# A change to a kernel

A Trainium2 kernel in Tile. Each change is traced through the code before it is run; then its result is given, and at the end why.

## The inputs

From the reference program:

~~~python
D_MODEL = 2048
BATCH = 1
SEQ = 512
DEPTH = 1
CHUNK = 64
PLE_DIM = 256
DN_HEADS = 16
DN_HEAD_DIM = 128
DN_WIDTH = DN_HEADS * DN_HEAD_DIM
SHORT_CONV = 4
CONV_CH = D_MODEL
CONV_KERNEL = 31
N_BRANCHES = 2
EPS = 1e-6
IN_SIZES = (3 * DN_WIDTH,
            DN_WIDTH,
            DN_HEADS,
            DN_HEADS,
            2 * CONV_CH,
            CONV_CH,
            N_BRANCHES * D_MODEL)
IN_COLS = sum(IN_SIZES)
kernel_name = "hybrid_gdn_conformer_streaming_block"
_drawn_inputs = setup_inputs
def setup_inputs(seed: int = 0) -> dict:
    key = jax.random.key(seed)
    ks = jax.random.split(key, 24)
    f32 = jnp.float32
    nrm = lambda k, shape, s: jax.random.normal(k, shape, f32) * s
    gain = lambda k, shape: 1.0 + 0.05 * jax.random.normal(k, shape, f32)
    dt = jnp.exp(jax.random.uniform(ks[7], (DEPTH, DN_HEADS), f32, np.log(1e-3), np.log(1e-1)))
    return {
        "x": nrm(ks[0], (BATCH, SEQ, D_MODEL), 1.0),
        "p": nrm(ks[1], (DEPTH, BATCH, SEQ, PLE_DIM), 1.0),
        "g_pre": gain(ks[2], (DEPTH, D_MODEL)),
        "w_in": nrm(ks[3], (DEPTH, D_MODEL, IN_COLS), D_MODEL ** -0.5),
        "b_gate": nrm(ks[4], (DEPTH, N_BRANCHES * D_MODEL), 0.02),
        "w_conv_qkv": nrm(ks[5], (DEPTH, SHORT_CONV, 3 * DN_WIDTH), SHORT_CONV ** -0.5),
        "a_log": jnp.log(jax.random.uniform(ks[6], (DEPTH, DN_HEADS), f32, 1.0, 16.0)),
        "dt_bias": dt + jnp.log(-jnp.expm1(-dt)),
        "g_dn_out": gain(ks[8], (DEPTH, DN_HEAD_DIM)),
        "w_dw": nrm(ks[9], (DEPTH, CONV_KERNEL, CONV_CH), CONV_KERNEL ** -0.5),
        "b_dw": nrm(ks[10], (DEPTH, CONV_CH), 0.02),
        "ln_g": gain(ks[11], (DEPTH, CONV_CH)),
        "ln_b": nrm(ks[12], (DEPTH, CONV_CH), 0.02),
        "w_br_a": nrm(ks[13], (DEPTH, DN_WIDTH, D_MODEL), DN_WIDTH ** -0.5),
        "w_br_b": nrm(ks[14], (DEPTH, CONV_CH, D_MODEL), CONV_CH ** -0.5),
        "w_out": nrm(ks[15], (DEPTH, D_MODEL, D_MODEL), D_MODEL ** -0.5),
        "g_post": gain(ks[16], (DEPTH, D_MODEL)),
        "w_ple_gate": nrm(ks[17], (DEPTH, D_MODEL, D_MODEL), D_MODEL ** -0.5),
        "w_ple_proj": nrm(ks[18], (DEPTH, PLE_DIM, D_MODEL), PLE_DIM ** -0.5),
        "g_ple": gain(ks[19], (DEPTH, D_MODEL)),
    }
def setup_inputs(seed=0):
    import zlib
    import numpy as np
    out = dict(_drawn_inputs(seed))
    spreads = {}
    factors = {'b_gate': 8.0, 'b_dw': 4.292, 'ln_g': 3.024, 'ln_b': 8.0}
    for name, (base, spread) in spreads.items():
        noise = np.random.default_rng([zlib.crc32(name.encode()), seed]).standard_normal(out[name].shape)
        drawn = base * np.exp(spread * noise) if base else spread * noise
        out[name] = __import__('jax').numpy.asarray(drawn.astype(out[name].dtype))
    for name, factor in factors.items():
        out[name] = (out[name] * factor).astype(out[name].dtype)
    return out
~~~

## The kernel

This version passes the check below. Parts that the changes do not touch are left out, as marked.

~~~python
from collections import deque
from contextlib import ExitStack
import numpy as np
import concourse.bass as bass
import concourse.tile as tile
from concourse import mybir
F32 = mybir.dt.float32
F32R = mybir.dt.float32r
AF = mybir.ActivationFunctionType
ALU = mybir.AluOpType
AX = mybir.AxisListType.X
P = 128
T = 512
NTT = T // P
D = 2048
NK = D // P
NH = 16
CHUNK = 64
EPS = 1e-6
PLE = 256
TAPS = 31
LOP = 23
# ... lines 23 to 28 stand in the diff
GLU_TILE0 = 65
ZB_TILE0 = 97
V_GPRE = 0
V_CONV = V_GPRE + NK
V_DW = V_CONV + QKV_TILES * 4
V_BDW = V_DW + NK * TAPS
V_LNG = V_BDW + NK
V_LNB = V_LNG + NK
V_GDN = V_LNB + NK
# ... lines 38 to 69 left out
def _body(ctx, tc, A, out):
    nc = tc.nc
    PSUM = bass.MemoryType.PSUM
    mm = nc.tensor.matmul
    const = ctx.enter_context(tc.tile_pool(name="const", bufs=1, side="right"))
    rawp = ctx.enter_context(tc.tile_pool(name="rawp", bufs=3, side="right"))
    ring = ctx.enter_context(tc.tile_pool(name="ring", bufs=4))
    hpool = ctx.enter_context(tc.tile_pool(name="hpool", bufs=32))
    slots = ctx.enter_context(tc.tile_pool(name="slots", bufs=21, side="right"))
    small = ctx.enter_context(tc.tile_pool(name="small", bufs=2, side="right"))
    dram = ctx.enter_context(tc.tile_pool(name="dram", bufs=1, space=bass.MemoryType.DRAM))
# ... lines 81 to 84 left out
    nc.gpsimd.memset(half_c, 0.5)
    mhalf_c = const.tile([P, 8], F32, name="mhalf_c")
    nc.gpsimd.memset(mhalf_c, -0.5)
    pin = tc.keep_in_program_order
    def cc(col, n=P):
        return cst[:, col:col + n]
    def vv(col, n=1):
# ... lines 92 to 98 stand in the diff
        src = prep_src.popleft()
        raw = rawp.tile([P, 1024], F32, tag="raw", name="raw", bufs=3)
        nc.sync.dma_start(raw, src)
        for q in range(2):
            rq = raw[:, q * T:(q + 1) * T]
            w = ring.tile([P, 1024], F32R, tag="w", name="w")
# ... lines 105 to 110 stand in the diff
    def next_piece():
        while len(prepped) < 3 and prep_src:
            prep()
        return prepped.popleft()
    jobs = deque()
    active = []
    def spawn(gen, period, key=None):
        active.append([gen, period, period, key])
    def tick():
        for a in list(active):
            a[2] -= 1
            if a[2] <= 0:
                steps = next(a[0], "end")
                if steps == "end":
                    active.remove(a)
                else:
                    a[2] = steps or a[1]
    def finish(key=None):
        while any(key is None or a[3] == key for a in active):
            for a in list(active):
                if (key is None or a[3] == key) and next(a[0], "end") == "end":
                    active.remove(a)
    def run_jobs():
        while jobs:
            jobs.popleft()()
    gps = ctx.enter_context(tc.tile_pool(name="gps", bufs=2, space=PSUM, side="right"))
    def w_in_tile(t):
        return A["w_in"][t]
    def gemm_cm(src, rhs, evac):
        if src is not None:
            prep_src.extend([src[0], src[1]])
        def job():
            ps = gps.tile([P, T], F32, tag="g", name="g")
            for qt in range(4):
                hi, lo = next_piece()
                for kk in range(4):
                    k = qt * 4 + kk
                    rh, rl = rhs[k]
                    wh = hi[:, kk * P:(kk + 1) * P]
                    wl = lo[:, kk * P:(kk + 1) * P]
                    mm(ps, wh, rh, start=(k == 0), stop=False)
                    tick()
                    mm(ps, wh, rl, start=False, stop=False)
                    tick()
                    mm(ps, wl, rh, start=False, stop=(k == NK - 1))
                    tick()
            evac(ps)
        jobs.append(job)
    hT = []
    pe_dram = dram.tile([4, NTT, P, T], F32, name="pe_dram")
    def embed_in():
        pT = []
        for k in range(2):
            pr = slots.tile([P, T], F32, tag="s", name="pr")
            nc.scalar.dma_start(pr, A["pT"][k])
            ph = slots.tile([P, T], F32R, tag="s", name="ph")
            nc.scalar.copy(ph, pr)
            pl = slots.tile([P, T], F32R, tag="s", name="pl")
            nc.vector.tensor_tensor(pl, pr, ph.bitcast(F32), ALU.subtract)
            pT.append((ph, pl))
        return pT
    def embed(j, pT, xps):
        ps = [xps.tile([P, T], F32, tag="xp", name="e_ps") for _ in range(NTT)]
        for k in range(2):
            wh, wl = prepped.popleft()
            lh, ll = pT[k]
            for tt in range(NTT):
                b = slice(tt * P, (tt + 1) * P)
                mm(ps[tt], lh[:, b], wh, start=k == 0, stop=False)
                mm(ps[tt], lh[:, b], wl, start=False, stop=False)
                mm(ps[tt], ll[:, b], wh, start=False, stop=k == 1)
        for tt in range(NTT):
# ... lines 183 to 186 left out
    def load_x():
        with tc.tile_pool(name="xin", bufs=1) as xin, tc.tile_pool(name="xps", bufs=6, space=PSUM) as xps:
# ... lines 189 to 229 left out
    g_dram = dram.tile([2, NTT, 4, P, T], F32, name="g_dram")
    zb_dram = dram.tile([NK, P, T], F32, name="zb_dram")
    def zb_tile(i, src=True):
        def f(ps):
            t = slots.tile([P, T], F32, tag="s", name="zb")
            nc.scalar.activation(t, ps, AF.Silu)
            nc.sync.dma_start(zb_dram[i], t)
# ... lines 237 to 239 left out
    LO, HI = slice(0, 256), slice(256, 512)
    B11, B12, B22, B21 = range(4)
    OPND = {"P1": "A11", "Q5": "S1", "P7": "S3", "P6": "S2", "P3": "S4", "P2": "A12", "Q4": "A22"}
    def stepper(gen, n=1):
        def f(k=None):
            for _ in range(n):
                next(gen, None)
        return f
    def z_phase():
# ... lines 249 to 252 left out
        S = {n: [None] * 4 for n in ("S1", "S2", "S3", "S4")}
# ... lines 254 to 261 left out
        def form():
            for k2 in range(4):
# ... lines 264 to 268 left out
                s1 = slots.tile([P, T], F32, tag="s", name="zsf")
                s3_ = slots.tile([P, T], F32, tag="s", name="zsf")
                both = [(2 * k2 + n, slice(n * 256, n * 256 + 256)) for n in range(2)]
# ... lines 272 to 304 left out
            raw = rawp.tile([P, 1024], F32, tag="raw", name="raw", bufs=3)
# ... lines 306 to 346 left out
        def run(products, side=None):
            ps = {pr: [zps.tile([P, T], F32, tag="z", name="zp") for _ in range(2)] for pr in products}
            for q in range(4):
                for pr in products:
                    for n in range(2):
                        wh, wl = piece()
                        for t in range(2):
                            lh, ll = opnd(OPND[pr], 2 * q + n, t)
                            mm(ps[pr][t], lh, wh, start=q + n == 0, stop=False)
                            mm(ps[pr][t], ll, wh, start=False, stop=False)
                            mm(ps[pr][t], lh, wl, start=False, stop=q == 3 and n == 1)
                    if side:
                        side()
            return ps
        def unit_s(name):
            return slots.tile([P, T], F32, tag="s", name=name)
# ... lines 363 to 378 left out
        gen = form()
# ... lines 380 to 386 left out
        for grp, jp in [(g, n) for g in WZ for n in range(2)]:
            rows = None if grp == "z" else bias_rows(grp, jp)
            ps = run(("P1", "Q5"), stepper(gen, 2))
            s1, s5 = [], []
# ... lines 391 to 399 left out
            u2 = [unit_s("zu") for _ in range(2)]
# ... lines 401 to 419 left out
    def ba_job():
        ps = gps.tile([P, T], F32, tag="g", name="g")
        for qt in range(4):
            hi, lo = next_piece()
            both = hi_lo[id(hi)]
# ... lines 425 to 439 left out
    hd = heads_ctx.enter_context(tc.tile_pool(name="hd", bufs=2))
    wps = heads_ctx.enter_context(tc.tile_pool(name="wps", bufs=2, space=PSUM))
    sps = heads_ctx.enter_context(tc.tile_pool(name="sps", bufs=4, space=PSUM))
    hp1 = heads_ctx.enter_context(tc.tile_pool(name="hp1", bufs=1))
# ... lines 444 to 453 left out
    VP = hp1.tile([P, 8, 2, 64], F32, name="VP")
# ... lines 455 to 461 left out
    def beta_decay(ps):
# ... lines 463 to 466 left out
        for tt in range(NTT):
# ... lines 468 to 536 left out
        blk = hp1.tile([P, P], F32R, name="blk")
# ... lines 538 to 543 left out
        for gi in range(NH // 2):
# ... lines 545 to 552 left out
            pr = wps.tile([P, T], F32, tag="w", name="r_ps")
# ... lines 554 to 556 left out
            ed = hd.tile([P, 2, NTT, 64], F32, tag="W", name="E_mk", bufs=1)
# ... lines 558 to 571 left out
        nc.scalar.activation(y, ps, AF.Copy, scale=vv(w0 + 3))
# ... lines 573 to 577 left out
        def f(ps):
            y = conv4(ps, 16 + h)
            kc = hd.tile([P, T], F32, tag="kc", name="kc", bufs=2)
            nc.scalar.activation(kc, y, AF.Silu)
            kq = hd.tile([P, NTT, 4, 64], F32, tag="kq", name="kq", bufs=4)
            nc.gpsimd.tensor_copy(kq[:, :, 0::3, :], kc.rearrange("p (t x i) -> p t x i", x=2, i=64))
            hstate[h].update(kc=kc, kq=kq)
        return f
    def evac_q(h):
        def f(ps):
            y = conv4(ps, h)
            nc.scalar.activation(hstate[h]["kq"][:, :, 1:3, :], y.rearrange("p (t x i) -> p t x i", x=2, i=64), AF.Silu)
        return f
    def evac_v(h):
        def f(ps):
            y = conv4(ps, 32 + h)
            vc = hd.tile([P, T], F32, tag="vc", name="vc", bufs=2)
            nc.scalar.activation(vc, y, AF.Silu)
            hstate[h].update(vc=vc)
        return f
    def head_scan(g, hh, G):
# ... lines 599 to 605 left out
        S = None
        for c in range(8):
# ... lines 608 to 623 left out
            if c < 7:
# ... lines 625 to 628 left out
                S2 = hd.tile([P, P], F32, tag="S", name="S", bufs=4)
# ... lines 630 to 633 left out
                S = S2
# ... lines 635 to 641 left out
        for tt in range(NTT):
# ... lines 643 to 650 left out
        for tt in range(NTT):
# ... lines 652 to 655 left out
        for tt in range(NTT):
# ... lines 657 to 663 left out
    def group(g):
# ... lines 665 to 671 left out
        W = hd.tile([P, 8, 2, 64], F32, tag="W", name="W", bufs=1)
# ... lines 673 to 762 left out
        for qd in (0, 2, 1, 3):
            r = slice(32 * qd, 32 * qd + 32)
            b, par = 32 * (qd % 2), qd // 2
            dst = VP[r, :, par, b:b + 32]
# ... lines 767 to 770 left out
        py = wps.tile([P, 8, 32], F32, tag="w", name="py")
# ... lines 772 to 807 left out
    u_t = [None] * NK
# ... lines 809 to 813 left out
    waiting = deque()
# ... lines 815 to 817 left out
        def f(ps):
            sg = cpool[0].tile([P, T], F32, tag=cpool[1], name="sg")
            nc.scalar.activation(sg, ps, AF.Sigmoid)
            sg_t[i] = sg
        return f
    def filtered(i, y):
        if not acc:
            acc.append(y)
# ... lines 826 to 828 left out
    def near(held=True):
        if not waiting or len(taken) == NK:
# ... lines 831 to 833 left out
        if ups and held:
            up = ups.tile([P, T], F32, tag="u", name="up")
            nc.scalar.copy(up, u)
# ... lines 837 to 842 left out
    def convs():
        ready = last = None
        while scanning[0] < NH // 2 - 1:
            yield 4
        while len(done) < NK:
            ready = ready or near()
            if not ready:
                if last and len(taken) == NK:
# ... lines 851 to 866 left out
    def side_convs():
        for _ in range(SIDE):
            while not waiting:
# ... lines 870 to 872 left out
            for s in range(1, TAPS):
                pr = s2.tile([P, T], F32, tag="s2", name="pr")
                nc.scalar.activation(pr[:, s:], u[:, 0:T - s], AF.Copy, scale=vv(w0 + TAPS - 1 - s))
                pin(nc.gpsimd.tensor_tensor(y[:, s:], y[:, s:], pr[:, s:], ALU.add))
# ... lines 877 to 879 left out
    def evac_glu_a(i):
        def f(ps):
            sg = sg_t.pop(i)
            nc.vector.tensor_tensor(sg, ps, sg, ALU.mult)
            waiting.append((i, sg))
        return f
    def glu_b(i):
        gemm_cm(w_in_tile(GLU_TILE0 + 16 + i), hT, evac_glu_b(i))
    def glu_a(i):
        gemm_cm(w_in_tile(GLU_TILE0 + i), hT, evac_glu_a(i))
    def glu_pair(i):
        glu_b(i)
        glu_a(i)
# ... lines 893 to 924 stand in the diff
        for h in pair:
            gemm_cm(w_in_tile(16 + h), hT, evac_k(h))
            gemm_cm(w_in_tile(h), hT, evac_q(h))
# ... lines 928 to 934 stand in the diff
    mixed = [[None] * 4 for _ in range(NTT)]
    gate_b = [[None] * 4 for _ in range(NTT)]
    jobs.append(lambda: spawn(convs(), CP, "convs"))
    for i in range(2, 5):
        glu_pair(i)
    run_jobs()
    finish("heads")
    heads_ctx.close()
    s2_ctx = ExitStack()
    lop = s2_ctx.enter_context(tc.tile_pool(name="lop", bufs=LOP))
    s2 = s2_ctx.enter_context(tc.tile_pool(name="s2", bufs=40 - LOP))
    yps = s2_ctx.enter_context(tc.tile_pool(name="yps", bufs=4, space=PSUM))
    ups = s2_ctx.enter_context(tc.tile_pool(name="ups", bufs=2, space=PSUM))
    cpool[:] = [s2, "s2"]
    low_part[0] = nc.gpsimd
    def low(n, name, dt=F32R):
        return lop.tile([P, T], dt, tag="lop", name=name) if n < LOP else s2.tile([P, T], dt, tag="s2", name=name)
    oT = []
    def split_oa():
        for h in range(NH):
            oh = low(2 * h, "oh")
            nc.scalar.copy(oh, o_a[h])
            ol = low(2 * h + 1, "ol")
            pin(nc.gpsimd.tensor_tensor(ol, o_a[h], oh.bitcast(F32), ALU.subtract))
            oT.append((oh, ol))
            yield
    jobs.append(lambda: spawn(side_convs(), 16, "convs"))
    branch_ps = {}
    def branch(W, j, q, lhs, evac, side=None):
        prep_src.extend([W[j, 2 * q], W[j, 2 * q + 1]])
        def job():
            if q == 0:
                branch_ps[j] = [yps.tile([P, T], F32, tag="y", name="yp") for _ in range(NTT)]
            ps = branch_ps[j]
            for k in range(4 * q, 4 * q + 4):
                wh, wl = next_piece()
                if side:
                    side(k)
                for tt in range(NTT):
                    b = slice(tt * P, (tt + 1) * P)
                    lh, ll = lhs[k]
                    mm(ps[tt], lh[:, b], wh, start=k == 0, stop=False)
                    tick()
                    mm(ps[tt], lh[:, b], wl, start=False, stop=False)
                    tick()
                    mm(ps[tt], ll[:, b], wh, start=False, stop=k == NK - 1)
                    tick()
            if q == 3:
                for tt in range(NTT):
                    evac(j, tt, ps[tt])
        jobs.append(job)
    def evac_ya(j, tt, ps):
        nc.vector.tensor_tensor(mixed[tt][j], ps, mixed[tt][j], ALU.mult)
    def load_gate(j):
        for tt in range(NTT):
            mixed[tt][j] = slots.tile([P, T], F32, tag="s", name="gt")
            nc.sync.dma_start(mixed[tt][j], g_dram[0, tt, j])
    ya = [(j, q) for j in range(4) for q in range(4)]
    def next_ya():
        j, q = ya.pop(0)
        if q == 1:
            jobs.append(lambda: load_gate(j))
        branch(A["w_br_a"], j, q, oT, evac_ya)
    for i in range(5, NK):
        glu_pair(i)
        if i == 5:
            jobs.append(lambda: spawn(split_oa(), 40, "oa"))
        if i == 11:
            jobs.append(lambda: finish("oa"))
        if i > 11:
            next_ya()
    uT = [None] * NK
    zb = [None] * NK
    ones = cc(C_ONES)
    def hp(name):
        return hpool.tile([P, T], F32, tag="h", name=name)
    def layer_norm():
        for i in range(NK):
            while i not in done:
                yield
            u_t[i] = hp("ur")
            nc.sync.dma_start(u_t[i], u_dram[i])
            yield 1
        low_part[0] = nc.vector
        pm = ups.tile([P, T], F32, tag="u", name="sum_ps")
        mm(pm, ones, acc[0], start=True, stop=True)
        mean = ups.tile([P, T], F32, tag="u", name="mean_ps")
        nc.scalar.activation(mean, pm, AF.Copy, scale=1.0 / D)
        acc2 = hp("acc2")
        yield 6
        for i in range(NK):
            u = u_t[i]
            pin(nc.vector.tensor_tensor(u, u, mean, ALU.subtract))
            sq = hp("lsq") if i else acc2
# ... lines 1029 to 1032 left out
        pvr = ups.tile([P, T], F32, tag="u", name="var_ps")
        for tt in range(NTT):
            mm(pvr[:, tt:tt + 1], acc2[:, tt * P:(tt + 1) * P], ones[:, 0:1], start=True, stop=True)
        var = lnp.tile([P, NTT], F32, name="var")
        nc.vector.tensor_scalar(var, pvr[:, 0:NTT], 1.0 / D, EPS, ALU.mult, ALU.add)
        rst = lnp.tile([P, NTT], F32, name="rst")
        nc.gpsimd.tensor_tensor(rst, var, mhalf_c[:, 0:NTT], ALU.pow)
# ... lines 1040 to 1077 stand in the diff
    CC = [None] * 8
    Sf = {}
    def sw_split(pool, tag, src):
        hi = pool.tile([P, T], F32R, tag=tag, name="oph")
        nc.scalar.copy(hi, src)
        lo = pool.tile([P, T], F32R, tag=tag, name="opl")
        nc.vector.tensor_tensor(lo, src, hi.bitcast(F32), ALU.subtract)
        return hi, lo
    cm = {}
    def halves(k2):
        for n in range(2):
            yield 2 * k2 + n, slice(n * 256, n * 256 + 256)
    def turned(kk):
        ps = gps.tile([P, T], F32, tag="g", name="tp")
        for tt in range(NTT):
            c = (kk % 4) * P
            nc.tensor.transpose(ps[:, tt * P:(tt + 1) * P], mixed[tt][kk // 4][:, c:c + P], ident)
        return ps
    def combine_low(k2):
        while added[k2 // 2] < NTT:
            yield
        ah = hpool.tile([P, T], F32R, tag="h", name="ah")
        al = hpool.tile([P, T], F32R, tag="h", name="al")
        s3_ = hpool.tile([P, T], F32, tag="h", name="sf")
        for kk, c in halves(k2):
            ps = turned(kk)
            yield 2
            cm[kk] = slots.tile([P, T], F32, tag="s", name="cm")
            nc.scalar.copy(cm[kk], ps)
            nc.scalar.copy(ah[:, c], cm[kk][:, LO])
            nc.vector.tensor_tensor(al[:, c], cm[kk][:, LO], ah[:, c].bitcast(F32), ALU.subtract)
            nc.vector.tensor_tensor(s3_[:, c], cm[kk][:, LO], cm[kk][:, HI], ALU.subtract)
            yield
        AW["A11"][k2] = (ah, al)
        Sf[k2] = s3_
    def combine_high(k2):
        while added[k2 // 2 + 2] < NTT:
            yield
        two = [turned(kk + 8) for kk, _ in halves(k2)]
        yield 2
        s1 = slots.tile([P, T], F32, tag="s", name="sf")
        for ps, (kk, c) in zip(two, halves(k2)):
            CC[kk] = sw_split(hpool, "h", ps)
        yield
        for ps, (kk, c) in zip(two, halves(k2)):
            nc.vector.tensor_tensor(s1[:, c], cm[kk][:, HI], ps[:, HI], ALU.subtract)
        AW["S1"][k2] = sw_split(hpool, "h", s1)
        yield
        for kk, c in halves(k2):
            nc.vector.tensor_tensor(s1[:, c], s1[:, c], cm[kk][:, LO], ALU.subtract)
        AW["S2"][k2] = sw_split(slots, "s", s1)
        yield
        for ps, (kk, c) in zip(two, halves(k2)):
            nc.vector.tensor_tensor(s1[:, c], ps[:, LO], s1[:, c], ALU.add)
# ... lines 1132 to 1160 stand in the diff
    lnp_ctx.close()
    s2_ctx.close()
# ... lines 1163 to 1172 stand in the diff
        return t
    def inv_rms(ss, tag):
        n = ss.shape[1]
        tot = fsm.tile([P, n], F32, name="tot" + tag)
        nc.vector.tensor_reduce(tot, ss, AX, ALU.add)
        nc.vector.tensor_scalar(tot, tot, 1.0 / D, EPS, ALU.mult, ALU.add)
        r = fsm.tile([P, n], F32, name="rms" + tag)
        nc.gpsimd.tensor_tensor(r, tot, mhalf_c[:, 0:n], ALU.pow)
        return r
    WHICH = {"P1": (WO, B11), "P2": (WO, B21), "P3": (WO, B22),
             "Q5": (sums, T1), "P6": (sums, T2), "P7": (sums, T3), "Q4": (sums, T4)}
    entries = deque()
    sources = deque()
    pieces = deque()
    count = [0]
    loads = [0]
    def load(jp, pr, q):
# ... lines 1190 to 1192 left out
            raw = rawp.tile([P, 1024], F32, tag="raw", name="raw", bufs=3)
        else:
            raw = s3.tile([P, 1024], F32, tag="rw", name="rw", bufs=5)
        src, blk = WHICH[pr]
        nc.sync.dma_start(raw, src[jp, blk, q])
        sources.append(raw)
    def split_piece():
# ... lines 1200 to 1203 left out
        for m in range(2):
            if n < 8:
                two.append(ring.tile([P, 1024], F32R, tag="w", name="wsp") if n % 3 < 2 else
                           s3.tile([P, 1024], F32R, tag="wx", name="wsp", bufs=5))
            elif n % 2 == 0:
                two.append(ring.tile([P, 1024], F32R, tag="w", name="wsp"))
            else:
                two.append(s3.tile([P, 1024], F32R, tag="wx", name="wsp", bufs=5))
        hi, lo = two
        nc.scalar.copy(hi, src)
        nc.vector.tensor_tensor(lo, src, hi.bitcast(F32), ALU.subtract)
        pieces.append((hi, lo))
    def next_piece_sw():
        while len(sources) < 5 and entries:
            load(*entries.popleft())
        while len(pieces) < (3 if count[0] < 10 else 4) and sources:
# ... lines 1220 to 1223 left out
    def mms(ps, pr, piece, q, t):
        wh, wl = piece
        for n in range(2):
            kk = 2 * q + n
            c = slice(n * T, n * T + T)
            lh, ll = mix_opnd(OPND[pr], kk, t)
            mm(ps, lh, wh[:, c], start=kk == 0, stop=False)
            mm(ps, ll, wh[:, c], start=False, stop=False)
            mm(ps, lh, wl[:, c], start=False, stop=kk == 7)
    banks = [-1]
    def bank():
# ... lines 1235 to 1237 left out
        return gps.tile([P, T], F32, tag="g", name="f")
    def run(products, side=None):
        ps = {}
        for q in range(4):
            for pr in products:
                piece = next_piece_sw()
                if q == 0:
                    ps[pr] = [bank() for _ in range(2)]
                for t in range(2):
                    mms(ps[pr][t], pr, piece, q, t)
                if side:
                    side()
        return ps
    def snap(home, ps):
        t = unit(home, "snap")
        nc.scalar.copy(t, ps)
        return t
    def add(dst, a, b):
        nc.vector.tensor_tensor(dst, a, b, ALU.add)
        return dst
    def minus(dst, a, b):
        nc.vector.tensor_tensor(dst, a, b, ALU.subtract)
        return dst
    x1 = [[None] * 4 for _ in range(NTT)]
# ... lines 1262 to 1266 left out
    def out_fin(jp, gp):
        def f(tt, n, c):
            j = 2 * jp + n
            junk = unit(S3_, "fjunk")
            nc.scalar.activation(junk, c, AF.Square, accum_out=ssm[:, tt, j:j + 1])
            nc.vector.tensor_tensor(c, c, gp[n], ALU.mult)
            x1[tt][j] = c
        return f
    def mix_opnd(name, kk, t):
        if name in ("A12", "A22"):
            c = (256 if name == "A22" else 0) + t * P
# ... lines 1278 to 1283 left out
    def load_x_again(tts, home):
        xr = {}
        for j in range(4):
            for tt in tts:
                xr[tt, j] = unit(home, "xr")
                nc.sync.dma_start(xr[tt, j], rows(A["x"], tt, j))
        return xr
    def post(tts, xr):
        rm = inv_rms(ssm[:, tts[0]:tts[0] + 2, :], f"m{tts[0]}")
        for j in range(4):
            for n, tt in enumerate(tts):
                nc.vector.scalar_tensor_tensor(x1[tt][j], x1[tt][j], rm[:, n:n + 1], xr.pop((tt, j)), ALU.mult, ALU.add)
            yield
            for k2 in (2 * j, 2 * j + 1):
                ps = bank()
                for n in range(4):
                    k = 2 * k2 + n // 2
                    nc.tensor.transpose(ps[:, n * P:(n + 1) * P], x1[tts[n % 2]][j][:, (k % 4) * P:(k % 4 + 1) * P], ident)
                xh = unit(HP_, "xh", F32R)
                nc.scalar.copy(xh, ps)
                xl = unit(HP_, "xl", F32R)
                nc.vector.tensor_tensor(xl, ps, xh.bitcast(F32), ALU.subtract)
                x1T[k2, tts[0] // 2] = (xh, xl)
                yield
    def drain(gen):
        for _ in gen:
            pass
    for jp, prs in ((0, ("P1", "P7")), (1, ("P1",)), (0, ("P2", "Q5", "P6", "P3", "Q4")), (1, ("Q5", "P6", "P3", "P2", "P7", "Q4"))):
        entries.extend((jp, pr, q) for pr in prs for q in range(4))
    def opening():
# ... lines 1314 to 1320 stand in the diff
    ps = run(("P7",), stepper(gen, 2))
    s7 = [snap(SLOT, x) for x in ps["P7"]]
    ps = run(("P1",), stepper(gen, 2))
    drain(gen)
    s1b = [snap(HP_, x) for x in ps["P1"]]
    ps = run(("P2",))
    for t in range(2):
        fin(t, 0, add(unit(S3_, "c11"), ps["P2"][t], s1[t]))
    ps = run(("Q5",))
    s5 = [snap(S3_, x) for x in ps["Q5"]]
    ps = run(("P6",))
    u2 = [add(s1[t], ps["P6"][t], s1[t]) for t in range(2)]
    d = [minus(unit(S3_, "d"), s5[t], u2[t]) for t in range(2)]
    u3 = [add(u2[t], s7[t], u2[t]) for t in range(2)]
    for t in range(2):
        fin(2 + t, 1, minus(s5[t], s5[t], u3[t]))
    ps = run(("P3",))
    for t in range(2):
        fin(t, 1, add(d[t], ps["P3"][t], d[t]))
    ps = run(("Q4",))
    for t in range(2):
        fin(2 + t, 0, add(u3[t], ps["Q4"][t], u3[t]))
    s1 = s1b
    gp = [bcast_row(A["g_post"], j) for j in (2, 3)]
    fin = out_fin(1, gp)
    ps = run(("Q5",))
    s5 = [snap(SLOT, x) for x in ps["Q5"]]
    xr = load_x_again(LOW, HP_)
    ps = run(("P6",))
    u2 = [add(unit(SLOT, "u2"), ps["P6"][t], s1[t]) for t in range(2)]
    d = [minus(unit(SLOT, "d"), s5[t], u2[t]) for t in range(2)]
    ps = run(("P3",))
    for t in range(2):
        fin(t, 1, add(d[t], ps["P3"][t], d[t]))
    ps = run(("P2",))
    for t in range(2):
        fin(t, 0, add(unit(SLOT, "c11"), ps["P2"][t], s1[t]))
    pgen = post(LOW, xr)
    ps = run(("P7",), stepper(pgen))
    u3 = [add(u2[t], ps["P7"][t], u2[t]) for t in range(2)]
    for t in range(2):
        fin(2 + t, 1, minus(s5[t], s5[t], u3[t]))
    xr = load_x_again(HIGH, SLOT)
    prep_src.extend(A["w_ple_gate"][j, kp] for j in (0, 0, 1, 2) for kp in range(8))
    ps = run(("Q4",), stepper(pgen, 3))
    drain(pgen)
    for t in range(2):
        fin(2 + t, 0, add(u3[t], ps["Q4"][t], u3[t]))
    def gemm_tm(lhs, evac, tts=ALL, side=None):
        ps = {tt: bank() for tt in tts}
        for k in range(NK):
            wh, wl = next_piece()
            if side:
                side(k)
            for tt in tts:
                lh, ll = lhs(k, tt)
                mm(ps[tt], lh, wh, start=k == 0, stop=False)
                mm(ps[tt], lh, wl, start=False, stop=False)
                mm(ps[tt], ll, wh, start=False, stop=k == NK - 1)
        for tt in tts:
            evac(tt, ps[tt])
    e_t4 = [[None] * 4 for _ in range(NTT)]
    def load_e(j):
        for tt in range(NTT):
            e_t4[tt][j] = unit(S3_ if j < 2 else SLOT, "e")
            nc.sync.dma_start(e_t4[tt][j], pe_dram[j, tt])
    held = []
    hold_raw = {}
    def hold(k):
        if k % 2 == 0:
            hold_raw[0] = rawp.tile([P, 1024], F32, tag="raw", name="raw", bufs=3)
# ... lines 1392 to 1395 left out
            w = pool.tile([P, 1024], F32R, tag=tag, name="wh", bufs=bufs)
            hi, lo = w[:, 0:T], w[:, T:]
        else:
            home = S3_ if k == 14 else SLOT
# ... lines 1400 to 1404 left out
        def f(tt, ps):
            e = e_t4[tt][3]
            sg = slots.tile([P, T], F32, tag="s", name="fsg")
            for h in range(2):
                c = slice(h * 256, h * 256 + 256)
                nc.scalar.activation(sg[:, c], ps[:, c], AF.Sigmoid)
                nc.vector.tensor_tensor(e[:, c], sg[:, c], e[:, c], ALU.mult)
                junk = slots.tile([P, T], F32, tag="s", name="fjunk")
                nc.scalar.activation(junk[:, c], e[:, c], AF.Square, accum_out=ssp[:, tt, 3 + h:4 + h])
            nc.vector.tensor_tensor(sg, e, gp, ALU.mult)
            e_t4[tt][3] = sg
        return f
    def ple_evac(j, gp):
        def f(tt, ps):
            sg = slots.tile([P, T], F32, tag="s", name="fsg")
            nc.scalar.activation(sg, ps, AF.Sigmoid)
            s = e_t4[tt][j]
            nc.vector.tensor_tensor(s, sg, s, ALU.mult)
            junk = slots.tile([P, T], F32, tag="s", name="fjunk")
            nc.scalar.activation(junk, s, AF.Square, accum_out=ssp[:, tt, j:j + 1])
            nc.vector.tensor_tensor(s, s, gp, ALU.mult)
        return f
    gp = bcast_row(A["g_ple"], 0)
    load_e(0)
    pgen = post(HIGH, xr)
    gemm_tm(x1_lhs, ple_evac(0, gp), LOW, stepper(pgen))
    for _ in pgen:
        pass
    gemm_tm(x1_lhs, ple_evac(0, gp), HIGH)
    load_e(1)
    gemm_tm(x1_lhs, ple_evac(1, bcast_row(A["g_ple"], 1)))
    load_e(2)
    load_e(3)
    gemm_tm(x1_lhs, ple_evac(2, bcast_row(A["g_ple"], 2)), ALL, lambda k: hold(k) if k < 12 else None)
    last = ple_last(bcast_row(A["g_ple"], 3))
    for k in range(12, NK):
        hold(k)
    for tt in range(NTT):
        ps = bank()
        for k in range(NK):
            wh, wl = held[k]
            lh, ll = x1_lhs(k, tt)
            mm(ps, lh, wh, start=k == 0, stop=False)
            mm(ps, lh, wl, start=False, stop=False)
            mm(ps, ll, wh, start=False, stop=k == NK - 1)
# ... lines 1450 to 1458 left out
def _tm_tiles(w):
    k = w.shape[0] // (2 * P)
    return np.ascontiguousarray(w.reshape(k, 2, P, 4, T).transpose(3, 0, 2, 1, 4).reshape(4, k, P, 2 * T))
def _sw_tiles(w):
    t = w.reshape(2, 4, 2, P, 2, 2, T).transpose(4, 0, 5, 1, 3, 2, 6)
    t = np.stack([t[:, 0, 0], t[:, 0, 1], t[:, 1, 1], t[:, 1, 0]], axis=1)
    return np.ascontiguousarray(t.reshape(2, 4, 4, P, 2 * T))
def _cols(v):
    return v.reshape(-1, P).T
def kernel(**inputs):
    import concourse.bacc as _bacc
    from concourse.bass_utils import run_bass_kernel_spmd as _run
# ... lines 1471 to 1474 left out
    dw = a["w_dw"].reshape(TAPS, NK, P).transpose(2, 1, 0).reshape(P, NK * TAPS)
# ... lines 1476 to 1479 left out
    arrays = {
        "x": np.ascontiguousarray(a["x"]),
        "pT": np.ascontiguousarray(a["p"][0].T.reshape(2, P, T)),
        "vecs": np.ascontiguousarray(vecs),
        "consts": _constants(),
        "w_in": _cm_tiles(w_in, cols),
        "w_z": _sw_tiles(w_in[:, Z_TILE0 * P:(Z_TILE0 + NH) * P]),
        "w_ga": _sw_tiles(w_in[:, 14368:14368 + D]),
# ... lines 1488 to 1494 stand in the diff
        "g_post": np.ascontiguousarray(a["g_post"].reshape(1, D)),
        "g_ple": np.ascontiguousarray(a["g_ple"].reshape(1, D)),
    }
    nc = _bacc.Bacc("TRN2", target_bir_lowering=False, num_devices=1, dynamic_dma_scratch_size=1024)
    feed, aps = {}, {}
    for name, arr in arrays.items():
# ... lines 1501 to 1509 left out
~~~

## The check

Each version is built for the chip and then run in the instruction-level simulator with its race detector on. The run must end, and the outputs must be finite and agree with the reference within bounds. A version can fail by a data race, a semaphore race, a deadlock, NaN or inf, wrong values, a read of memory that it has not written, or a refusal by the build. The simulator fills memory that was never written with NaN and refuses most reads of bytes that still belong to an earlier tile. Tile gives a tile its slot at its first write; tiles of one tag take their slots in the order in which the code first writes them, while other ready work may be reordered; a deadlock over slots is found when the kernel is built.

## Change 1, to the kernel above

~~~diff
--- before.py
+++ after.py
@@ -23,6 +23,7 @@
 HP = 4
 CP = 10
 SIDE = 2
+PRE = 7
 QKV_TILES = 48
 Z_TILE0 = 48
 BA_TILE = 64
@@ -92,7 +93,7 @@
         return vec[:, col:col + n]
     prep_src = deque()
     prepped = deque()
-    low_part = [nc.vector]
+    low_part = deque([nc.vector])
     def prep():
         if not prep_src:
             return
@@ -105,6 +106,7 @@
             hi, lo = w[:, 0:T], w[:, T:]
             nc.scalar.copy(hi, rq)
             low_part[0].tensor_tensor(lo, rq, hi.bitcast(F32), ALU.subtract)
+            low_part.rotate(-1)
             hi_lo[id(hi)] = w.rearrange("p (s c) -> p s c", s=2)
             prepped.append((hi, lo))
     hi_lo = {}
@@ -893,32 +895,38 @@
     WO = A["w_out"]
     T1, T2, T3, T4 = range(4)
     sums = dram.tile([2, 4, 4, P, 1024], F32, name="wo_sums")
-    def presum():
+    sums_b = dram.tile([2, 4, 4, P, 1024], F32, name="wb_sums")
+    def presum(W, total):
         for jp in range(2):
             for q in range(4):
-                cs = [slice(n * T, n * T + T) for n in range(2)]
-                a = [slots.tile([P, T], F32, tag="s", name="wsum") for n in range(2)]
-                def take(t, blk, add):
-                    for n in range(2):
-                        nc.gpsimd.dma_start(t[n], WO[jp, blk, q][:, cs[n]], **(dict(accum_op=ALU.add) if add else {}))
-                        yield
-                def give(t, m):
-                    for n in range(2):
-                        nc.gpsimd.dma_start(sums[jp, m, q][:, cs[n]], t[n])
-                        yield
-                yield from take(a, B11, False)
-                b = [slots.tile([P, T], F32, tag="s", name="wsum") for n in range(2)]
-                yield from take(b, B12, False)
-                yield from take(a, B12, True)
-                yield from take(b, B22, True)
-                yield from give(a, T1)
-                yield from give(b, T3)
-                yield from take(a, B22, True)
-                yield 24
-                yield from give(a, T2)
-                yield from take(a, B21, True)
-                yield 24
-                yield from give(a, T4)
+                for n in range(2):
+                    c = slice(n * T, n * T + T)
+                    a, b = [slots.tile([P, T], F32, tag="s", name="wsum") for _ in range(2)]
+                    def take(t, blk, **add):
+                        nc.gpsimd.dma_start(t, W[jp, blk, q][:, c], **add)
+                    def give(t, m):
+                        nc.gpsimd.dma_start(total[jp, m, q][:, c], t)
+                    ADD = dict(accum_op=ALU.add)
+                    take(a, B11)
+                    yield
+                    take(b, B12)
+                    yield 2 * PRE
+                    take(a, B12, **ADD)
+                    yield
+                    take(b, B22, **ADD)
+                    yield 2 * PRE
+                    give(a, T1)
+                    yield
+                    give(b, T3)
+                    yield 2 * PRE
+                    take(a, B22, **ADD)
+                    yield 3 * PRE
+                    give(a, T2)
+                    yield 3 * PRE
+                    take(a, B21, **ADD)
+                    yield 3 * PRE
+                    give(a, T4)
+                    yield
     rest = deque([lambda i=i: zb_tile(i) for i in range(FILL, NK)] + [f for i in range(2) for f in (lambda i=i: glu_b(i), lambda i=i: glu_a(i))])
     for g in range(NH // 2):
         pair = (2 * g, 2 * g + 1)
@@ -928,7 +936,8 @@
             gemm_cm(w_in_tile(32 + h), hT, evac_v(h))
         jobs.append(lambda g=g: spawn(group(g), HP, "heads"))
         if g == 0:
-            jobs.append(lambda: spawn(presum(), 13, "presum"))
+            jobs.append(lambda: spawn(presum(A["w_br_b"], sums_b), PRE, "presum"))
+            jobs.append(lambda: spawn(presum(WO, sums), PRE, "presum"))
         for _ in range(2):
             if rest:
                 rest.popleft()()
@@ -1040,38 +1049,65 @@
         dg = hp("dg")
         for tt in range(NTT):
             nc.vector.tensor_scalar(dg[:, tt * P:(tt + 1) * P], ident, rst[:, tt:tt + 1], None, ALU.mult)
-        for i in range(3):
+        for i in order[:3]:
             load_zb(i)
         yield 12
         rstd = ups.tile([P, T], F32, tag="u", name="rstd_ps")
         mm(rstd, ones, dg, start=True, stop=True)
         yield 6
-        for i in range(NK):
+        for n, i in enumerate(order):
             u = u_t[i]
             pin(nc.vector.tensor_tensor(u, u, rstd, ALU.mult))
             nc.scalar.activation(u, u, AF.Silu, scale=vv(V_LNG + i), bias=vv(V_LNB + i))
             yield 6
-            if i + 3 < NK:
-                load_zb(i + 3)
+            if n + 3 < NK:
+                load_zb(order[n + 3])
             nc.vector.tensor_tensor(u, u, zb[i], ALU.mult)
-            uh = low(0, "uh")
-            nc.scalar.copy(uh, u)
-            ul = low(LOP if i < 33 - LOP else 0, "ul")
-            nc.vector.tensor_tensor(ul, u, uh.bitcast(F32), ALU.subtract)
-            uT[i] = (uh, ul)
+            if i < 8:
+                if i % 2 == 0:
+                    ua[i // 2] = low(0, "uh"), low(0, "ul")
+                c = slice((i % 2) * 256, (i % 2) * 256 + 256)
+                uh, ul = [x[:, c] for x in ua[i // 2]]
+                nc.scalar.copy(uh, u[:, LO])
+                nc.vector.tensor_tensor(ul, u[:, LO], uh.bitcast(F32), ALU.subtract)
+            else:
+                uh, ul = low(0, "uh"), low(LOP if i == NK - 1 else 0, "ul")
+                nc.scalar.copy(uh, u)
+                nc.vector.tensor_tensor(ul, u, uh.bitcast(F32), ALU.subtract)
+                uT[i] = uh, ul
             yield 6
+        low_part.append(nc.gpsimd)
+        for k2 in range(4):
+            s1, s3_ = hp("usf"), hp("usf")
+            both = list(halves(k2))
+            for dst, x, a, y, b, op, name in ((s1, 0, HI, 8, HI, ALU.subtract, "S1"), (s1, -1, None, 0, LO, ALU.subtract, "S2"),
+                                              (s3_, 0, LO, 0, HI, ALU.subtract, "S3"), (s1, -1, None, 8, LO, ALU.add, "S4")):
+                for kk, c in both:
+                    nc.vector.tensor_tensor(dst[:, c], dst[:, c] if a is None else u_t[kk + x][:, a], u_t[kk + y][:, b], op)
+                yield 5
+                uS[name][k2] = sw_split(*((s2, "s2") if name in ("S1", "S2") else (hpool, "h")), dst)
+                yield 6
     def load_zb(i):
         zb[i] = hp("zb")
         nc.sync.dma_start(zb[i], zb_dram[i])
+    order = [k + 8 * n for k in range(8) for n in range(2)]
+    ua = [None] * 4
+    uS = {n: [None] * 4 for n in ("S1", "S2", "S3", "S4")}
     norm = layer_norm()
     jobs.append(lambda: spawn(norm, 4, "norm"))
     while ya:
         next_ya()
     added = [0] * 4
-    def evac_yb(j, tt, ps):
-        gt = gate_b[tt][j]
-        nc.vector.tensor_tensor(gt, ps, gt, ALU.mult)
-        m = mixed[tt][j]
+    SLOT, HP_, S2_, LO_ = (slots, "s"), (hpool, "h"), (s2, "s2"), (lop, "lop")
+    def unit(home, name, dt=F32):
+        return home[0].tile([P, T], dt, tag=home[1], name=name)
+    def gate_in(home, tts, j):
+        for tt in tts:
+            gate_b[tt][j] = unit(home, "gb")
+            nc.sync.dma_start(gate_b[tt][j], g_dram[1, tt, j])
+    def fin_b(tt, j, c):
+        gt, m = gate_b[tt][j], mixed[tt][j]
+        nc.vector.tensor_tensor(gt, c, gt, ALU.mult)
         nc.vector.tensor_tensor(m, m, gt, ALU.add)
         added[j] += 1
     AW = {n: [None] * 4 for n in ("A11", "S1", "S2", "S3", "S4")}
@@ -1132,29 +1168,116 @@
         AW["S4"][k2] = sw_split(slots, "s", s1)
         yield
     def split_mixed():
-        for part, k2 in ((combine_low, 0), (combine_low, 1), (combine_high, 0), (combine_high, 1),
-                         (combine_low, 2), (combine_low, 3), (combine_high, 2), (combine_high, 3)):
-            yield from part(k2)
+        for part in (combine_low, combine_high):
+            for k2 in range(4):
+                yield from part(k2)
     def split_s3():
         for k2 in range(4):
             AW["S3"][k2] = sw_split(s3, "s3", Sf.pop(k2))
             yield
-    def load_gate_b(j):
-        for tt in range(NTT):
-            gate_b[tt][j] = s2.tile([P, T], F32, tag="s2", name="gb")
-            nc.sync.dma_start(gate_b[tt][j], g_dram[1, tt, j])
-    def wanted(k):
-        while uT[min(k + 1, NK - 1)] is None:
+    WB = A["w_br_b"]
+    WHICH_B = {"P1": (WB, B11), "P2": (WB, B21), "P3": (WB, B22),
+               "Q5": (sums_b, T1), "P6": (sums_b, T2), "P7": (sums_b, T3), "Q4": (sums_b, T4)}
+    def wanted(kk):
+        while uT[kk + 8] is None:
             next(norm)
-    mix = split_mixed()
-    for n, j in enumerate((0, 2, 1, 3)):
+    def b_opnd(name, kk, t):
+        if name in ("A12", "A22"):
+            c = (256 if name == "A22" else 0) + t * P
+            return [x[:, c:c + P] for x in uT[kk + 8]]
+        c = (kk % 2) * 256 + t * P
+        return [x[:, c:c + P] for x in (ua if name == "A11" else uS[name])[kk // 2]]
+    b_banks = [0]
+    def b_bank():
+        b_banks[0] += 1
+        if (b_banks[0] - 1) % 6 < 4:
+            return yps.tile([P, T], F32, tag="y", name="yp")
+        return gps.tile([P, T], F32, tag="g", name="yg")
+    def b_job(jp, products, done_, gates=(), first=False):
         for q in range(4):
-            if q == 1:
-                jobs.append(lambda j=j: load_gate_b(j))
-            branch(A["w_br_b"], j, q, uT, evac_yb, wanted if n == 0 else None)
-        if n == 0:
-            jobs.append(lambda: finish())
-            jobs.append(lambda: spawn(mix, 10, "mix"))
+            for pr in products:
+                W, blk = WHICH_B[pr]
+                prep_src.append(W[jp, blk, q])
+        def job():
+            for g_ in gates:
+                gate_in(*g_)
+            ps = {pr: [b_bank() for _ in range(2)] for pr in products}
+            for q in range(4):
+                for n in range(2):
+                    kk = 2 * q + n
+                    if first:
+                        wanted(kk)
+                for pr in products:
+                    for n in range(2):
+                        kk = 2 * q + n
+                        wh, wl = next_piece()
+                        for t in range(2):
+                            lh, ll = b_opnd(OPND[pr], kk, t)
+                            mm(ps[pr][t], lh, wh, start=kk == 0, stop=False)
+                            tick()
+                            mm(ps[pr][t], ll, wh, start=False, stop=False)
+                            tick()
+                            mm(ps[pr][t], lh, wl, start=False, stop=kk == 7)
+                            tick()
+            done_(ps)
+        jobs.append(job)
+    LOW, HIGH = (0, 1), (2, 3)
+    b_u = [dict() for _ in range(2)]
+    def snap_b(home, ps):
+        t = unit(home, "bsnap")
+        nc.scalar.copy(t, ps)
+        return t
+    def tt_b(dst, a, b, op):
+        nc.vector.tensor_tensor(dst, a, b, op)
+        return dst
+    def branch_b():
+        mix = split_mixed()
+        def p1(jp, ps):
+            b_u[jp]["s1"] = [snap_b(HP_, x) for x in ps["P1"]]
+        def p2(jp, ps):
+            for t in range(2):
+                fin_b(t, 2 * jp, tt_b(unit(HP_, "bc"), ps["P2"][t], b_u[jp]["s1"][t], ALU.add))
+        def q5(jp, ps):
+            b_u[jp]["s5"] = [snap_b(HP_ if jp == 0 else LO_, x) for x in ps["Q5"]]
+        def p6(jp, ps):
+            u = b_u[jp]
+            home = HP_ if jp == 0 else LO_
+            s1 = u.pop("s1")
+            u["u2"] = [tt_b(unit(home, "bu"), ps["P6"][t], s1[t], ALU.add) for t in range(2)]
+            u["d"] = [tt_b(unit(home, "bd"), u["s5"][t], u["u2"][t], ALU.subtract) for t in range(2)]
+        def p7(jp, ps):
+            u = b_u[jp]
+            s5 = u.pop("s5")
+            for t in range(2):
+                tt_b(u["u2"][t], ps["P7"][t], u["u2"][t], ALU.add)
+                fin_b(2 + t, 2 * jp + 1, tt_b(s5[t], s5[t], u["u2"][t], ALU.subtract))
+        def p3(jp, ps):
+            for t, d in enumerate(b_u[jp].pop("d")):
+                fin_b(t, 2 * jp + 1, tt_b(d, ps["P3"][t], d, ALU.add))
+        def q4(jp, ps):
+            for t, u2 in enumerate(b_u[jp].pop("u2")):
+                fin_b(2 + t, 2 * jp, tt_b(u2, ps["Q4"][t], u2, ALU.add))
+        def first(jp):
+            def f(ps):
+                p1(jp, ps)
+                p2(jp, ps)
+            return f
+        def with_(fn, jp):
+            return lambda ps: fn(jp, ps)
+        b_job(0, ("P1", "P2"), first(0), [(SLOT, LOW, 0)], True)
+        b_job(1, ("P1",), with_(p1, 1))
+        b_job(1, ("P2",), with_(p2, 1), [(SLOT, LOW, 2)])
+        jobs.append(lambda: finish("norm"))
+        for jp in range(2):
+            b_job(jp, ("Q5",), with_(q5, jp))
+            b_job(jp, ("P6",), with_(p6, jp))
+            b_job(jp, ("P7",), with_(p7, jp), [(LO_, HIGH, 2 * jp + 1)])
+            b_job(jp, ("P3",), with_(p3, jp), [(LO_, LOW, 2 * jp + 1)])
+            b_job(jp, ("Q4",), with_(q4, jp), [(LO_, HIGH, 2 * jp)])
+            if jp == 0:
+                jobs.append(lambda: spawn(mix, 9, "mix"))
+        return mix
+    mix = branch_b()
     lnp_ctx = ExitStack()
     lnp = lnp_ctx.enter_context(tc.tile_pool(name="lnp", bufs=1))
     run_jobs()
@@ -1163,10 +1286,8 @@
     s3 = ctx.enter_context(tc.tile_pool(name="s3", bufs=20))
     fps = ctx.enter_context(tc.tile_pool(name="fps", bufs=6, space=PSUM))
     fsm = ctx.enter_context(tc.tile_pool(name="fsm", bufs=1))
-    LOW, HIGH, ALL = (0, 1), (2, 3), (0, 1, 2, 3)
-    SLOT, HP_, S3_ = (slots, "s"), (hpool, "h"), (s3, "s3")
-    def unit(home, name, dt=F32):
-        return home[0].tile([P, T], dt, tag=home[1], name=name)
+    ALL = (0, 1, 2, 3)
+    S3_ = (s3, "s3")
     def bcast_row(src, j, home=S3_):
         t = unit(home, "grow")
         nc.scalar.dma_start(t, src[:, j * T:(j + 1) * T].broadcast_to([P, T]))
@@ -1314,7 +1435,7 @@
         yield from split_s3()
         yield from mix
     gen = opening()
-    ps = run(("P1",), stepper(gen))
+    ps = run(("P1",), stepper(gen, 2))
     s1 = [snap(S3_, x) for x in ps["P1"]]
     gp = [bcast_row(A["g_post"], j) for j in (0, 1)]
     fin = out_fin(0, gp)
@@ -1488,7 +1609,7 @@
         "w_gb": _sw_tiles(w_in[:, 14368 + D:14368 + 2 * D]),
         "b_gate": np.ascontiguousarray(a["b_gate"].reshape(1, 2 * D)),
         "w_br_a": _tm_tiles(a["w_br_a"]),
-        "w_br_b": _tm_tiles(a["w_br_b"]),
+        "w_br_b": _sw_tiles(a["w_br_b"]),
         "w_out": _sw_tiles(a["w_out"]),
         "w_ple_gate": _tm_tiles(a["w_ple_gate"]),
         "w_ple_proj": _tm_tiles(a["w_ple_proj"])[:, 0],
~~~

### Trace

1. The hunks, in order.
 - `PRE = 7` is added.
 - `low_part` becomes a one-element deque, and `prep` rotates it after each split.
 - `presum` takes `(W, total)`, works on one 512-column half at a time with two "s" tiles, and is spawned twice. A new DRAM tile `sums_b` has shape [2,4,4,P,1024].
 - `layer_norm` walks `order`, packs the low-token halves of u_t[0..7] into four `ua` pairs (lop), keeps u_t[8..15] as `uT`, then forms `uS` S1..S4 (s2 and hpool).
 - `evac_yb` becomes `fin_b`, and `gate_in` replaces `load_gate_b`.
 - `split_mixed` runs all low parts, then all high parts.
 - `branch_b` replaces the plain w_br_b GEMM with seven products per jp, using yps and gps banks.
 - `unit`, `LOW` and `HIGH` move up; the opening uses `stepper(gen, 2)`; w_br_b is laid out by `_sw_tiles`.

2. Deque. With one element, `low_part.rotate(-1)` changes nothing, and `low_part[0] = nc.gpsimd` and `low_part[0] = nc.vector` still assign. After `low_part.append(nc.gpsimd)` there are two engines, used alternately. The operands `lo`, `rq` and `hi` are SBUF tiles, which GpSimd may touch. Closed.

3. Presum algebra. Tile a is B11, then +B12 gives T1, +B22 gives T2, +B21 gives T4. Tile b is B12+B22 = T3. This equals the former sums. Each accumulate overlaps its predecessor's bytes in the same tile, so Tile's tracking orders it on the earlier completion, which the Trainium skill's DMA page demands for accumulating DMAs.

4. Is presum traced to the end before `sums_b` is read? Per (jp,q,n) the waits are 7+14+7+14+7+14+21+21+21+7 = 133 ticks, and 16 trips give 2128. A `gemm_cm` job has 48 ticks. After g=0 there remain 7 groups × 6 GEMMs × 48 = 2016, plus the `rest` jobs and the glu pairs 2..15 (28 GEMMs, 1344 ticks). The generators end long before the first w_br_b job, so dropping the global `finish()` does not cut them short. Live "s" tiles stay at four (two generators × a,b), as with the old two pairs.

5. Layout and piece order. `_sw_tiles` yields [jp, blk, q, P, n*512+col], blocks in order B11,B12,B22,B21, with column jp*1024 + half*512, so j = 2*jp + half. `b_job` queues one source per (q, pr); `prep` splits it into two pieces, n=0 and 1; the job pops for q, for pr, for n. For ("P1","P2") at q=0: P1 kk0, P1 kk1, P2 kk0, P2 kk1. The orders agree.

6. Left operands. S1 = u[kk]HI−u[kk+8]HI, S2 = S1−u[kk]LO, S3 = u[kk]LO−u[kk]HI, S4 = S2+u[kk+8]LO. With B sums T1=B11+B12, T2=T1+B22, T3=B12+B22 and T4=T2+B21, these are the signs that `combine_low` and `combine_high` use. The index `kk + x` with x=-1 is never evaluated, because `a is None` selects `dst`. The evacuations give P2+s1 (t,2jp), s5−(u2+P7) (2+t,2jp+1), d+P3 (t,2jp+1) and u2+P7+Q4 (2+t,2jp). `p7` updates u2 in place before `q4` reads it, but d was formed in `p6` from the old u2, as required.

7. First use of `ua`. `order` is 0,8,1,9,... so `uT[kk+8]` is assigned only after the half of `ua[kk//2]` for kk. `wanted(kk)` runs for both n before the matmuls of that q. At q=0: kk 0 and 1, all written. At q=3: uT[15], the last one. `uS` is read from Q5 on, after `finish("norm")`. Closed.

8. lop and s2 slots. lop has 23: ua takes 8, uT 16 minus one `ul` (i=15, in s2) = 15, total exactly 23. s2 has 40−23 = 17: that one plus S1,S2 at 4×2×2 = 16, total 17. Do the LO_ gates and snaps then fit? ua is last read by the second job (P1, jp1), which frees 8. jp0 takes gates two at a time in three jobs. jp1 peaks at s5 2 + u2 2 + d 2 + HIGH gate 2 = 8, and P3's gates wait only for s5 and gates whose last reads stand earlier. The fit is exact, with no slot waiting on a later reader of its own chain.

9. hpool (32). At k2=0 of the sums: 16 u_t + 2 scratch + 4 operands, plus at most 4 snaps. u_t leaves four at a time as S3/S4 grows by four. In jp0: 16 operands + s1 of both jp 4 + s5,u2,d 6 = 26. In jp1: 16 + s1 2 + `ah`,`al`,`sf` 12 = 30. In the opening: A11 8 + CC 16 + S1 8 = 32, but Sf (4) is live until `split_s3`, which precedes `yield from mix`; `s1b` is snapped after the second P1, the last read of A11, frees 8. Fits.

10. slots (21). mixed 16, SLOT gates at most 4. `combine_low` adds 8 cm; mixed j=0 leaves after kk 3 (peak 20) and j=1 after kk 7. Then comes the high part with s7: P1 and P7 give 16 steps, of which `split_s3` takes 4, so about two whole k2 (5 yields each) and part of the third are done, hidden opening lines aside. Held then: mixed j3 4, cm 4, S2/S4 8, s1 1, s7 2 = 19. The S2 subtraction is the last read of cm[4],cm[5], so 17; S2 makes 19, S4 21. Next, s1 leaves, mixed j3 goes after its transposes, and the rest peaks below 21. Tight, but it fits.

11. PSUM banks. yps 4 + ups 2 + gps 2 = 8 banks. `b_bank` by count: job 1 yps×4; P1 jp1 gps; P2 and Q5 jp0 yps; P6 gps; P7, P3 yps; Q4 gps; jp1 Q5, P6 yps; P7 gps; P3, Q4 yps. Does `turned` (gps) meet P7's gps pair in mid-accumulation? The mix spawn has period 9: transposes at ticks 9,20,31,42,53,64,75,86, while Q5 and P6 of jp1 span 96 ticks. All eight are traced before P7 opens. `combine_high` then waits on added[2], completed only by the last Q4. No crossing, and every group has a bank to itself with `start` once, so the zero-region rule of the Trainium skill's PSUM page is kept.

12. `AW["A11"][3]` is set at tick 97, before w_out reads it. The gates cover (LOW,0),(LOW,2),(HIGH,2jp+1),(LOW,2jp+1),(HIGH,2jp), so each added[j] reaches 4 and `combine_high` is not starved. Vector ops have one PSUM input at most.

13. Does norm wait in lop on oT readers traced later? The first `uh` uses `low(0, ...)` as before and branch a does not depend on norm's output, so PE can go on and release. The pinned vector line `pin(nc.vector.tensor_tensor(u, u, rstd, ALU.mult))` does not itself need lop. zb needs hpool: 16+4 plus scratch, under 32. No cycle shows.

14. Weighing. The riskiest item is the exact lop/s2 fit (23 and 17), lop's shared by gates and snaps; lop's closes by the last A11 read in `b_job(1, ("P1",), ...)`. Remaining doubt is scheduling over slots and the left-out opening lines. Forecast: passes.

Verdict before the run: it passes the check (chance of passing: 77 in 100).

### Result

The version passed the check. It also gave the right result on a Trainium2 chip.

## Why change 1 passed

A near version deadlocked:

~~~text
DeadlockException: Deadlock detected!
Tile opl_18131 (needed by I-18132, InstTensorTensor from kernel.py::1117) is waiting for a slot of tag 's2' of pool 's2' (bufs=17); all of that tag's slots are held by oph_17769, oph_17796, oph_17813, oph_17894, oph_17911, oph_17988, oph_18013, oph_18090, oph_18129, opl_17771, opl_17798, opl_17815, opl_17896, opl_17913, opl_17990, opl_18015, opl_18092.
Tile yg_18397 (needed by I-18407, InstMatmult from kernel.py::1213) is waiting for a slot of tag 'g' of pool 'gps' (bufs=2); all of that tag's slots are held by yg_18115, yg_18116.
[cut]
~~~

From that version to this one:

~~~diff
--- before.py
+++ after.py
@@ -1072,9 +1072,12 @@
                 nc.vector.tensor_tensor(ul, u[:, LO], uh.bitcast(F32), ALU.subtract)
             else:
-                uT[i] = sw_split(s2 if i == 15 else lop, "s2" if i == 15 else "lop", u)
+                uh, ul = low(0, "uh"), low(LOP if i == NK - 1 else 0, "ul")
+                nc.scalar.copy(uh, u)
+                nc.vector.tensor_tensor(ul, u, uh.bitcast(F32), ALU.subtract)
+                uT[i] = uh, ul
             yield 6
         low_part.append(nc.gpsimd)
         for k2 in range(4):
-            s1, s3_ = [slots.tile([P, T], F32, tag="s", name="usf") for _ in range(2)]
+            s1, s3_ = hp("usf"), hp("usf")
             both = list(halves(k2))
             for dst, x, a, y, b, op, name in ((s1, 0, HI, 8, HI, ALU.subtract, "S1"), (s1, -1, None, 0, LO, ALU.subtract, "S2"),
~~~

The likeliest place to break is the tag "s2" with `bufs=40 - LOP`, which is 17 slots. S1 and S2 take a hi and a lo tile for each of four `k2`: 16. That leaves one slot for uT. `low(0, "uh"), low(LOP if i == NK - 1 else 0, "ul")` sends only the last `ul` there; lop then holds 8 `ua` tiles and 15 of uT, exactly its 23.

The near version wrote `sw_split(s2 if i == 15 else lop, ...)`, so both tiles of uT[15] went to s2. That makes 18 wanted, while lop held 8 + 14 = 22 and kept one slot idle. The message agrees: nine `oph` and eight `opl` hold all 17 slots, and `opl_18131` is the eighteenth. The diff's other change moves the two `usf` tiles from `slots` to `hpool`; the printed part of the message names neither of those pools. By order it is likely the low half of S2 at `k2` 3, with oph_17769 and opl_17771 being uT[15].

None of these can leave first. S1 and S2 are last read by Q5 and P6 of jp 1, uT[15] by Q4 of jp 1, and P6 of jp 0, whose `u2` is needed to evacuate the yps banks written ahead of theirs (P7 and P3 of jp 0), needs the missing tile. `yg_18397` is likely P6's bank; the rest of the message is cut. The rule comes from the code and the message: a tag's live tiles may not exceed `bufs` when every release stands behind the tile that waits.

The trace in hindsight. Step 8 decided it: "that one plus S1,S2 at 4×2×2 = 16, total 17", beside 8 + 15 = 23 in lop. The near run shows that one more tile in s2 deadlocks. Recounted and matching: 133 ticks and 2128 in step 4, the 30 for jp1 in step 9, the 21 of step 10, the bank sequence and ticks 9 to 86 in step 11.

The slot part of step 10 leaned on left-out lines, "hidden opening lines aside", and step 13 ended on "No cycle shows" without a full proof. The clean build settles the doubt over slots; the chip's right result was reported separately.

To carry over. When a change fills two pools to their last slot, count live tiles per tag for the exact routing line, a helper that puts both halves of a pair in one pool included, and check whether any holder's last read stands before the waiting tile's reader.
